# A change to a kernel

A Trainium2 kernel in Tile for eight cores. Each change is traced through the code before it is run; then its result is given, and at the end why.

## The inputs

From the reference program:

~~~python
D_MODEL = 2048
BATCH = 1
SEQ = 512
DEPTH = 1
GRID_W = 64
CTX_LEN = 256
HG_HEADS = 8
HG_DK = 128
HG_DV = 128
HG_WIDTH = HG_HEADS * HG_DV
HG_CHUNK = 32
ATT_HEADS = 8
ATT_KV_HEADS = 2
HEAD_DIM = 128
ATT_WIDTH = ATT_HEADS * HEAD_DIM
WINDOW = 128
ATT_BLOCK = 128
ROPE_THETA = 10000.0
D_MIX = HG_WIDTH + ATT_WIDTH
HG_COLS = 3 * HG_HEADS * HG_DK + 2 * HG_HEADS * HG_DV
ATT_COLS = (ATT_HEADS + 2 * ATT_KV_HEADS) * HEAD_DIM
IN_COLS = HG_COLS + ATT_COLS
D_FF = ((8 * D_MODEL + 3 * 256 - 1) // (3 * 256)) * 256
N_MOD = 6
RMS_EPS = 1e-6
NEG_INF = -1e30
LB_SLACK = 1.0
kernel_name = "hymba_style_hgrn2_window_gqa_dit_block"
_drawn_inputs = setup_float32
def setup_float32(seed: int = 0) -> dict:
    key = jax.random.key(0)
    ks = jax.random.split(key, 17)
    nrm = lambda k, shape, s: s * jax.random.normal(k, shape, jnp.float32)
    hg_lb = nrm(ks[9], (DEPTH + 1, 2, HG_HEADS * HG_DK), 0.1).at[DEPTH].add(LB_SLACK)
    return {
        "x": nrm(ks[0], (BATCH, SEQ, D_MODEL), 1.0),
        "c": nrm(ks[1], (BATCH, D_MODEL), 1.0),
        "ctx": nrm(ks[2], (BATCH, CTX_LEN, D_MODEL), 1.0),
        "c_ctx": nrm(ks[3], (D_MODEL,), 1.0),
        "w_mod": nrm(ks[4], (DEPTH, D_MODEL, N_MOD * D_MODEL), 0.5 * D_MODEL ** -0.5),
        "b_mod": nrm(ks[5], (DEPTH, N_MOD * D_MODEL), 0.01),
        "norm_mix_g": 1.0 + nrm(ks[6], (DEPTH, D_MODEL), 0.05),
        "norm_ffn_g": 1.0 + nrm(ks[7], (DEPTH, D_MODEL), 0.05),
        "w_in": nrm(ks[8], (DEPTH, D_MODEL, IN_COLS), D_MODEL ** -0.5),
        "hg_lb": hg_lb,
        "hg_norm_g": 1.0 + nrm(ks[10], (DEPTH, HG_DV), 0.05),
        "q_norm_g": 1.0 + nrm(ks[11], (DEPTH, HEAD_DIM), 0.05),
        "k_norm_g": 1.0 + nrm(ks[12], (DEPTH, HEAD_DIM), 0.05),
        "attn_sink": nrm(ks[13], (DEPTH, ATT_HEADS), 1.0),
        "w_out": nrm(ks[14], (DEPTH, D_MIX, D_MODEL), D_MIX ** -0.5),
        "w_gate_up": nrm(ks[15], (DEPTH, D_MODEL, 2 * D_FF), D_MODEL ** -0.5),
        "w_down": nrm(ks[16], (DEPTH, D_FF, D_MODEL), D_FF ** -0.5),
    }
def setup_float32(seed=0):
    import zlib
    import numpy as np
    out = dict(_drawn_inputs(seed))
    spreads = {}
    factors = {'ctx': 4.188,
     'b_mod': 5.477,
     'norm_mix_g': 5.85,
     'norm_ffn_g': 3.647,
     'hg_norm_g': 6.611,
     'q_norm_g': 8.0,
     'k_norm_g': 8.0,
     'attn_sink': 8.0}
    for name, (base, spread) in spreads.items():
        noise = np.random.default_rng([zlib.crc32(name.encode()), seed]).standard_normal(out[name].shape)
        drawn = base * np.exp(spread * noise) if base else spread * noise
        out[name] = __import__('jax').numpy.asarray(drawn.astype(out[name].dtype))
    for name, factor in factors.items():
        out[name] = (out[name] * factor).astype(out[name].dtype)
    return out
def setup_inputs():
    return {k: jnp.asarray(v).astype(jnp.bfloat16) for k, v in setup_float32(0).items()}
~~~

## The kernel

This version passes the check below. Parts that the changes do not touch are left out, as marked.

~~~python
import numpy as np
import concourse.bass as bass
from concourse import mybir
BF = mybir.dt.bfloat16
F32 = mybir.dt.float32
U8 = mybir.dt.uint8
ALU = mybir.AluOpType
ACTF = mybir.ActivationFunctionType
AX = mybir.AxisListType.X
ALL = [list(range(8))]
EPS = 1e-6
def input_shard_spec():
# ... lines 13 to 40 left out
def _consts():
# ... lines 42 to 47 left out
    ident = (s == t).astype(np.float32)
# ... lines 49 to 52 left out
def kernel(tc, ins, outs):
# ... lines 54 to 67 left out
    wd_d = ins["w_down"][0]
    bmod = ins["b_mod"][0]
    from contextlib import ExitStack
    with ExitStack() as st:
        E = st.enter_context
        big = E(tc.tile_pool(name="big", bufs=1))
        sm = E(tc.tile_pool(name="sm", bufs=1))
        K = 1024
        def B(name, shape, dt, off, **kw):
            return big.tile(shape, dt, name=name, offset=int(off), **kw)
        def R2(name, shape, dt, off):
            return big.tile(shape, dt, name=name, tag="r_" + name, bufs=2, offset=int(off))
        def S2(name, shape, dt):
            return sm.tile(shape, dt, name=name, tag="s_" + name, bufs=2)
        Wf = B("Wf", [128, 2, 16, 128], BF, 0)
        Wi = B("Wi", [128, 16, 128], BF, 8 * K)
        Waq = B("Waq", [128, 16, 128], BF, 12 * K)
        Wqg = B("Wqg", [128, 2, 16, 128], BF, 16 * K)
        Wkv = [B("Wkv0", [128, 8, 512], BF, 24 * K), B("Wkv1", [128, 8, 512], BF, 96 * K)]
        hTl = B("hTl", [128, 16, 512], BF, 32 * K)
# ... lines 88 to 90 left out
        HB = 104 * K
        tt = B("tt", [128, 2, 768], F32, HB)
        lf = B("lf", [128, 2, 768], F32, HB + 6 * K)
        pc = B("pc", [128, 2, 800], F32, HB + 12 * K)
        ek = B("ek", [128, 2, 768], F32, HB + 19 * K)
        eq = B("eq", [128, 2, 512], F32, HB + 25 * K)
        kinv = B("kinv", [128, 2, 768], BF, HB + 29 * K)
        qdec = B("qdec", [128, 2, 512], BF, HB + 32 * K)
        kiT = B("kiT", [128, 2, 6, 128], BF, HB + 34 * K)
        CG = B("CG", [128, 4, 2, 2, 32], F32, HB + 37 * K)
        SG = B("SG", [128, 4, 2, 2, 32], F32, HB + 39 * K)
        kv_all = B("kv_all", [128, 8, 2, 96], BF, HB + 41 * K)
        scm = B("scm", [128, 2, 512], BF, HB + 45 * K)
        qsb = B("qsb", [128, 512], F32, HB + 47 * K)
        x1g_all = [B("x1ga0", [128, 8, 2, 258], BF, 153 * K), B("x1ga1", [128, 8, 2, 256], BF, 162 * K)]
        mg_h = [B(f"mg_h{h}", [128, 8, 256], BF, (170 + 4 * h) * K) for h in range(2)]
        mg_a = [B(f"mg_a{h}", [128, 8, 256], BF, (178 + 4 * h) * K) for h in range(2)]
        wA = B("wA", [128, 16, 256], BF, 0)
# ... lines 109 to 116 stand in the diff
        nc.sync.dma_start(xs[0:64, :], x[bass.ds(pid * 64, 64), :])
        nc.scalar.dma_start(xs[64:96, :], ctx[:, :])
        cc_in = sm.tile([128, 2, 16], BF, name="cc_in")
        nc.scalar.dma_start(cc_in[:, 0, :], ins["c"][0].rearrange("(p j) -> p j", p=128))
        nc.scalar.dma_start(cc_in[:, 1, :], ins["c_ctx"].rearrange("(p j) -> p j", p=128))
        identf = sm.tile([128, 128], F32, name="identf")
        nc.scalar.dma_start(identf[:], cst_d[:, 0:128])
        def wmload(chunk):
            t = big.tile([128, 16, 256], BF, name=f"wm{chunk}", tag="wm", bufs=3, offset=80 * K)
            nc.sync.dma_start(t[:], wmod[:, :, bass.ds(pid * 256 + chunk * 2048, 256)])
            return t
        def wload(g):
            o = pid * 128 + col_src[g]
            dst = Wf[:, g] if g < 2 else Wi[:] if g == 2 else Waq[:] if g == 3 else Wqg[:, g - 4]
# ... lines 131 to 133 left out
        def gate(ap):
            k_ = ngate[0]
            ngate[0] += 1
            nc.sync.dma_start(scr[0:1, k_:k_ + 1], ap)
# ... lines 138 to 148 left out
        ident = sm.tile([128, 128], BF, name="ident")
        nc.vector.tensor_copy(ident[:], identf[:])
        ones_r = sm.tile([128, 1], BF, name="ones_r")
        nc.vector.memset(ones_r[:], 1.0)
        one_row = sm.tile([1, 128], BF, name="one_row")
# ... lines 154 to 161 left out
        ps1 = E(tc.tile_pool(name="ps1", bufs=1, space=bass.MemoryType.PSUM))
        PB = 2048
        def mm(shape=[128, 512], name="mm"):
            return ps1.tile(shape, F32, name=name, tag="mm", bufs=2, offset=2 * PB)
        def tr(shape, name="tr", dt=BF):
            return ps1.tile(shape, dt, name=name, tag="tr", bufs=2, offset=0)
        shared = [modall[:], xg_c[:], xg_l[:, :, 0:8, :], xg_l[:, :, 8:16, :], mg_a[0][:], mg_a[1][:], mg_h[0][:], mg_h[1][:], shf_all[:],
                  x1g_all[0][:, :, :, 0:256], x1g_all[1][:], ssq_all[0][:], ssq_all[1][:]]
        cm1 = tc.collective(replica_groups=ALL, shared_outs=[modall[:], xg_c[:], xg_l[:], kv_all[:], mg_a[0][:], mg_a[1][:], mg_h[0][:], mg_h[1][:], shf_all[:],
                            x1g_all[0][:], x1g_all[1][:], ssq_all[0][:], ssq_all[1][:]], sems=len(shared) + 1)
        cc1 = cm1.__enter__()
        S = cc1.sems
        nsem = [0]
        def ag(dst, src, pat, cc=None, sems=None, a2a=False):
            if cc is None:
                sem = S[nsem[0]]
                nsem[0] += 1
                cc = cc1
            else:
                sem = sems.pop(0)
            cc.remote_dma_broadcast_einops(dst, src, remote_sem=sem, **{"rearrange" if a2a else "repeat": pat})
            cc.wait_inc(sem, 16, acquire=[dst])
        def POW(ap, p=128, f=1):
            nc.gpsimd.tensor_tensor(ap, ap, mhalf[0:p, :].broadcast_to((p, f)), op=ALU.pow)
# ... lines 186 to 193 left out
        scc = sm.tile([128, 2, 16], BF, name="scc")
# ... lines 195 to 232 left out
        hng = sm.tile([128, 1], F32, name="hng")
# ... lines 234 to 238 left out
        kt = sm.tile([96, 2, 2, 2, 32], F32, name="kt")
# ... lines 240 to 247 left out
        msk = sm.tile([128, 2, 512], U8, name="msk")
# ... lines 249 to 255 left out
        def guload(dst, col, n):
            nc.sync.dma_start(dst, wgu_d[:, :, bass.ds(GUC + col, n)])
# ... lines 258 to 261 left out
        for lc, src, sl in ((1, xhc, slice(64, 96)), (0, xhl, slice(0, 64))):
# ... lines 263 to 289 left out
        with tc.manual_schedule(engines={EN.Activation}):
# ... lines 291 to 294 left out
            qoff = (256, 0)
# ... lines 296 to 308 left out
        def rope_mul(src, cg, sg_, n, p):
            ra = R2("ra", [128, 2, 2, 2, 32], F32, 68 * K)
            rb = R2("rb", [128, 2, 2, 2, 32], F32, 70 * K)
            pv = src.rearrange("p q (b w f) -> p q b w f", b=2, w=2)
            nc.vector.tensor_tensor(ra[0:p], pv, cg, op=ALU.mult)
            for w in range(2):
                nc.vector.tensor_tensor(rb[0:p, :, :, w, :], pv[:, :, :, 1 - w, :], sg_[:, :, :, w, :], op=ALU.mult)
            return ra, rb
# ... lines 317 to 320 left out
        for q in range(2):
            sqj = S2("sqj", [128, 128], BF)
# ... lines 323 to 332 left out
        kvb = B("kvb", [96, 4, 128], BF, HB + 32 * K)
        nc.scalar.copy(kvb[:, 2:4, :], pkv[:, 2:4, :])
        rak, rbk = rope_mul(pkv[:, 0:2, :], kt[:, None, 0].broadcast_to((96, 2, 2, 2, 32)), kt[:, None, 1].broadcast_to((96, 2, 2, 2, 32)), 2, 96)
        qrk = R2("qr", [128, 2, 128], F32, 72 * K)
        nc.vector.tensor_tensor(qrk[0:96].rearrange("p q d -> p (q d)"), rak[0:96].rearrange("p q b w f -> p (q b w f)"), rbk[0:96].rearrange("p q b w f -> p (q b w f)"), op=ALU.add)
        for q in range(2):
            nc.vector.tensor_scalar(kvb[:, q, :], qrk[0:96, q, :], ssk[:, q:q + 1], None, op0=ALU.mult)
        pkt = tr([128, 4, 96], name="pkt")
        for q in range(4):
            nc.tensor.transpose(pkt[:, q, :], kvb[:, q, :], ident[0:96, 0:96])
        kvs = B("kvs", [128, 8, 2, 96], BF, 75 * K)
        pkt_v = pkt[:].rearrange("p (w h) t -> p h w t", h=2)
        nc.vector.tensor_copy(kvs[:, 0:4], pkt_v[:, 0:1].broadcast_to((128, 4, 2, 96)))
# ... lines 346 to 353 stand in the diff
        brow = sm.tile([1, 256], BF, name="brow")
        nc.sync.dma_start(brow[:], bmod[bass.ds(pid * 256 + 5 * 2048, 256)][None, :])
        lnh = sm.tile([128, 1], F32, name="lnh")
        nc.gpsimd.memset(lnh[:], float(np.log(0.5)))
        vi = B("vi", [128, 6, 128], BF, 56 * K)
        vv = B("vv", [128, 6, 128], BF, 57.5 * K)
        pic = mm([128, 2, 128], name="pic")
# ... lines 361 to 363 left out
        nc.scalar.copy(vi[:, 0:2, :], pic[:])
        pil = mm([128, 4, 128], name="pil")
        for i in range(4):
            for j in range(16):
                nc.tensor.matmul(pil[:, i, :], hTl[:, j, i * 128:(i + 1) * 128], Wi[:, j, :], start=(j == 0), stop=(j == 15))
        nc.scalar.copy(vi[:, 2:6, :], pil[:])
        for d in range(2):
            M = pc[:, d, 32:32 + 768].rearrange("p (c t) -> p c t", t=64)[:, :, 0:1]
            src = pc[:, d, 1:769] if d == 0 else pc[:, d, 0:768]
            nc.vector.tensor_tensor(lf[:, d, :].rearrange("p (c t) -> p c t", t=64), src.rearrange("p (c t) -> p c t", t=64),
# ... lines 374 to 417 stand in the diff
        vblk = [[0, 1, 2, 3, 4, 5], [2, 3, 4, 5, 0, 1]]
        Wst = [[B(f"Ws{d}{b}", [128, 128], F32, 62 * K + (2 * d + b) * 512) for b in range(2)] for d in range(2)]
# ... lines 420 to 479 stand in the diff
                nc.tensor.matmul(ps_[:, 512:640], ident[:], mbias[:, 0, :], start=False, stop=(n == 3), skip_group_check=True)
            if n < 3:
                nc.tensor.matmul(ps_[:, 512 + (nb - 1) * 128:512 + nb * 128], ident[:], mbias[:, 1, :], start=False, stop=True, skip_group_check=True)
            nt = 2 + nb
            sc = ps_[:, 256:256 + nt * 128]
            mx = sm.tile([128, 2], F32, name=f"mx{n}")
            nc.vector.reduce_max(mx[:, 0:1], sc, axis=AX)
            nc.vector.tensor_scalar(mx[:, 1:2], mx[:, 0:1], nrq[:, n:n + 1], nsink[:, 0:1], op0=ALU.mult, op1=ALU.min)
            P = big.tile([128, 640], BF, name="P", tag="r_P", bufs=4, offset=75 * K)
            sme = sm.tile([128, 4], F32, name=f"sme{n}")
            nc.scalar.activation(P[:, 0:nt * 128], sc, ACTF.Exp, scale=rqk[:, n:n + 1], bias=mx[:, 1:2], accum_out=sme[:, 0:1])
            nc.scalar.activation(sme[:, 1:2], nsink[:, 1:2], ACTF.Exp, bias=mx[:, 1:2])
            Pn[n] = (P, sme)
        def attn_norm(n):
            P, sme = Pn[n]
            nt = 2 + len([b for b in (n - 1, n, n + 1) if 0 <= b < 4])
            nc.vector.tensor_tensor(sme[:, 2:3], sme[:, 0:1], sme[:, 1:2], op=ALU.add)
            nc.vector.reciprocal(sme[:, 3:4], sme[:, 2:3])
            nc.vector.tensor_scalar(P[:, 0:nt * 128], P[:, 0:nt * 128], sme[:, 3:4], None, op0=ALU.mult)
            Pn[n] = P
        def attn_back(n):
# ... lines 501 to 511 stand in the diff
            Pn[n] = PT
        def attn_pv(n):
# ... lines 514 to 553 stand in the diff
            src = (mg_h, mg_a)[part][hf]
            for h in range(2):
# ... lines 556 to 566 stand in the diff
            x1s = R2("x1s", [128, 2, 256], BF, HB + 12 * K)
            x1q = R2("x1q", [128, 2, 256], BF, HB + 14 * K)
            for h in range(2):
# ... lines 570 to 587 stand in the diff
            nc.gpsimd.tensor_tensor(ssq_all[hf][:, 0:2], ssq_all[hf][:, 0:2], ssq_all[hf][:, 2:4], op=ALU.add)
            nc.gpsimd.tensor_tensor(r1[:], ssq_all[hf][:, 0], ssq_all[hf][:, 1], op=ALU.add)
# ... lines 590 to 598 stand in the diff
            nc.scalar.copy(r_[:], pr[:])
# ... lines 600 to 606 stand in the diff
        act_all = [B(f"act{h}", [128, 8, 6, 256], BF, (104 + 24 * h) * K) for h in range(2)]
# ... lines 608 to 629 stand in the diff
        def gate_up(hf, t, mid=None, pre=None):
            if pre:
                pg, pu_ = pre
            else:
                pg = gate_mm(hf, t)
                pu_ = gate_mm(hf, t + 6) if t < 5 else None
            if mid:
                mid()
            g1 = R2("g1", [128, 256], F32, 176 * K)
            gs = R2("gs", [128, 256], BF, 180 * K)
            nc.vector.tensor_tensor(g1[:], pg, rsb[hf][:], op=ALU.mult)
            if t < 5:
                u1 = R2("u1", [128, 256], F32, 178 * K)
                nc.scalar.activation(gs[:], g1[:], ACTF.Silu, bias=bias[:, t:t + 1])
                nc.vector.tensor_tensor(u1[:], pu_, rsb[hf][:], op=ALU.mult)
                nc.vector.scalar_tensor_tensor(act_my[hf][:, t, :], u1[:], bias[:, t + 6:t + 7], gs[:], op0=ALU.add, op1=ALU.mult)
            else:
                u2 = R2("u2", [64, 256], BF, 181 * K)
# ... lines 648 to 654 stand in the diff
            for t in range(6):
                for r in range(8):
                    kp = 128 if t < 5 else 64
                    nc.tensor.matmul(py[:], act_all[hf][0:kp, r, t, o:o + 128], wd[0:kp, r, t, :], start=first, stop=(t == 5 and r == 7))
                    first = False
            y1 = R2("y1", [128, 256], F32, 182 * K)
            nc.vector.tensor_tensor(y1[:], py[:], gtf[:], op=ALU.mult)
            yb = R2("yb", [128, 256], BF, 184 * K)
# ... lines 663 to 711 stand in the diff
        mod2(2)
        gtm = sm.tile([128, 2], F32, name="gtm")
        Gf = sm.tile([128, 2], F32, name="Gf")
        nc.vector.tensor_tensor(gtm[:], pm2[:, 0, :], bcol(2), op=ALU.add)
        nc.vector.tensor_tensor(Gf[:], pm2[:, 1, :], bcol(4), op=ALU.add)
        nc.vector.scalar_tensor_tensor(Gf[:], Gf[:], 1.0, cols[:, 14:16], op0=ALU.add, op1=ALU.mult)
# ... lines 718 to 770 stand in the diff
            for hf in range(2):
                for t in range(6):
                    if hf == 1 or t > 2:
                        gate_up(hf, t)
# ... lines 775 to 783 stand in the diff
~~~

## The check

Each version is built for the chip and then run in the instruction-level simulator with its race detector on. The run must end, and the outputs must be finite and agree with the reference within bounds. A version can fail by a data race, a semaphore race, a deadlock, NaN or inf, wrong values, a read of memory that it has not written, or a refusal by the build. The simulator fills memory that was never written with NaN and refuses most reads of bytes that still belong to an earlier tile. Tile gives a tile its slot at its first write; tiles of one tag take their slots in the order in which the code first writes them, while other ready work may be reordered; a deadlock over slots is found when the kernel is built.

## Change 1, to the kernel above

~~~diff
--- before.py
+++ after.py
@@ -109,8 +109,7 @@
         wB = B("wB", [128, 16, 256], BF, 24 * K)
         wC = B("wC", [128, 16, 256], BF, 8 * K)
         wD = B("wD", [128, 16, 256], BF, 16 * K)
-        wE = B("wE", [128, 16, 256], BF, 32 * K)
-        wF = B("wF", [128, 16, 128], BF, 40 * K)
+        wE = B("wE", [128, 16, 2, 192], BF, 32 * K)
         EN = mybir.EngineType
         E(tc.manual_schedule(engines={EN.SP, EN.Pool}))
         xs = B("xs", [96, 2048], BF, 32 * K)
@@ -346,8 +345,8 @@
         nc.vector.tensor_copy(kvs[:, 4:8], pkt_v[:, 1:2].broadcast_to((128, 4, 2, 96)))
         ag(kv_all[:].rearrange("p r w t -> p r (w t)"), kvs[:].rearrange("p r w t -> p r (w t)"), "R p S f -> S p R f", a2a=True)
         wload(5)
+        gate(kvs[0:1, 0, 0, 0:1])
         wm_gm = wmload(2)
-        gate(kv_all[0:1, 0, 0, 0:1])
         wm_sf = wmload(4)
         xown = sm.tile([128, 4, 256], BF, name="xown")
         nc.sync.dma_start(xown[:], x[:, bass.ds(pid * 256, 256)].rearrange("(n p) c -> p n c", p=128))
@@ -374,44 +373,53 @@
                                     M.broadcast_to((128, 12, 64)), op=ALU.subtract)
             sgn = 1.0 if d == 0 else -1.0
             nc.scalar.activation(ek[:, d, :], lf[:, d, :], ACTF.Exp, scale=-sgn)
-            nc.scalar.activation(eq[:, d, :], lf[:, d, qoff[d]:qoff[d] + 512], ACTF.Exp, scale=sgn, bias=lnh[:])
             nc.vector.scalar_tensor_tensor(kinv[:, d, :], tt[:, d, :], -1.0, ek[:, d, :], op0=ALU.mult, op1=ALU.mult)
         dd = sm.tile([128, 2, 11], F32, name="dd")
         Mall = pc[:, :, 32:32 + 768].rearrange("p d (c t) -> p d c t", t=64)[:, :, :, 0]
         nc.vector.tensor_tensor(dd[:], Mall[:, :, 1:12], Mall[:, :, 0:11], op=ALU.subtract)
         nc.scalar.activation(dd[:], dd[:], ACTF.Exp)
-        wm_hf = wmload(3)
+        E(tc.manual_schedule(engines={EN.PE, EN.DVE, EN.Activation}))
+        def pb(b, shape, name, dt=F32):
+            return ps1.tile(shape, dt, name=name, tag=f"k{b}", bufs=1, offset=b * PB)
+        def pb2(b, shape, name):
+            return ps1.tile(shape, F32, name=name, tag=f"kk{b}", bufs=1, offset=b * PB)
         wo = B("wo", [128, 16, 256], BF, 48 * K)
         nc.sync.dma_start(wo[:], wo_d)
-        guload(wA[:], 0, 256)
-        guload(wB[:], 5632, 256)
         rqk = sm.tile([128, 4], F32, name="rqk")
         nrq = sm.tile([128, 4], F32, name="nrq")
         qTs = B("qTs", [128, 4, 128], BF, 59 * K)
-        def aq_tiles(i2):
-            pl = mm([128, 2, 128], name="pl")
-            for i in range(2):
-                for j in range(16):
-                    nc.tensor.matmul(pl[:, i, :], hTl[:, j, (2 * i2 + i) * 128:(2 * i2 + i + 1) * 128], Waq[:, j, :], start=(j == 0), stop=(j == 15))
+        pls = {}
+        def aq_mm(i2, i, bank):
+            if i == 0:
+                pls[i2] = pb(bank, [128, 2, 128], "pl")
+            for j in range(16):
+                nc.tensor.matmul(pls[i2][:, i, :], hTl[:, j, (2 * i2 + i) * 128:(2 * i2 + i + 1) * 128], Waq[:, j, :], start=(j == 0), stop=(j == 15))
+        def aq_stat(i2):
             sl = slice(2 * i2, 2 * i2 + 2)
             for i in range(2):
                 sqj = S2("sqj", [128, 128], BF)
-                nc.scalar.activation(sqj[:], pl[:, i, :], ACTF.Square, accum_out=rqk[:, 2 * i2 + i:2 * i2 + i + 1])
-            nc.vector.tensor_scalar(rqk[:, sl], rqk[:, sl], 128 * EPS, None, op0=ALU.add)
+                nc.scalar.activation(sqj[:], pls[i2][:, i, :], ACTF.Square, accum_out=rqk[:, 2 * i2 + i:2 * i2 + i + 1])
+            nc.gpsimd.tensor_scalar(rqk[:, sl], rqk[:, sl], 128 * EPS, None, op0=ALU.add)
             POW(rqk[:, sl], 128, 2)
             nc.gpsimd.tensor_scalar(nrq[:, sl], rqk[:, sl], -1.0, None, op0=ALU.mult)
-            ra, rb = rope_mul(pl[:], CG[:, sl], SG[:, sl], 2, 128)
-            qkb = R2("qkb", [128, 2, 128], BF, 74 * K)
+        qkbs = {}
+        def aq_rope(i2):
+            sl = slice(2 * i2, 2 * i2 + 2)
+            ra, rb = rope_mul(pls[i2][:], CG[:, sl], SG[:, sl], 2, 128)
+            qkb = R2("qkb", [128, 2, 128], BF, 74.5 * K)
             nc.vector.tensor_tensor(qkb[:].rearrange("p q d -> p (q d)"), ra[:].rearrange("p q b w f -> p (q b w f)"), rb[:].rearrange("p q b w f -> p (q b w f)"), op=ALU.add)
-            pk = tr([128, 2, 128], name="pk2")
+            qkbs[i2] = qkb
+        def aq_T(i2):
+            sl = slice(2 * i2, 2 * i2 + 2)
+            pk = pb(0, [128, 2, 128], "pk2", BF)
             for i in range(2):
-                nc.tensor.transpose(pk[:, i, :], qkb[:, i, :], ident[:])
+                nc.tensor.transpose(pk[:, i, :], qkbs[i2][:, i, :], ident[:])
             nc.vector.tensor_copy(qTs[:, sl, :], pk[:])
         def v_tiles():
             vTc = B("vTc", [128, 768], BF, 60 * K)
-            nc.scalar.copy(vTc[:, 0:256].rearrange("p (r t) -> p r t", r=8), kv_all[:, :, 1, 64:96])
-            nc.vector.tensor_copy(vTc[:, 256:768].rearrange("p (r t) -> p r t", r=8), kv_all[:, :, 1, 0:64])
-            pk = tr([128, 6, 128], name="pkv6")
+            nc.gpsimd.tensor_copy(vTc[:, 0:256].rearrange("p (r t) -> p r t", r=8), kv_all[:, :, 1, 64:96])
+            nc.gpsimd.tensor_copy(vTc[:, 256:768].rearrange("p (r t) -> p r t", r=8), kv_all[:, :, 1, 0:64])
+            pk = pb(0, [128, 6, 128], "pkv6", BF)
             for b in range(6):
                 nc.tensor.transpose(pk[:, b, :], vTc[:, b * 128:(b + 1) * 128], ident[:])
             nc.scalar.copy(vv[:], pk[:])
@@ -420,60 +428,111 @@
         Rb = [B(f"Rb{d}", [128, 8, 128], BF, (64 + 2 * d) * K) for d in range(2)]
         order = [list(range(12)), list(range(11, -1, -1))]
         def kin_T(d):
-            pk = tr([128, 6, 128], name="pkT")
+            pk = pb(d, [128, 6, 128], "pkT", BF)
             for b in range(6):
                 nc.tensor.transpose(pk[:, b, :], kinv[:, d, b * 128:(b + 1) * 128], ident[:])
             nc.vector.tensor_copy(kiT[:, d, :, :], pk[:])
-        def u_group(grp):
-            pu2 = [ps1.tile([128, 2, 2, 128], F32, name="pu", tag=f"pu{h_}", bufs=1, offset=(6 + h_) * PB) for h_ in range(2)]
+        pus = {}
+        def u_mm(grp, bank):
+            pu2 = pus[grp] = [pb(bank + h_, [128, 2, 2, 128], "pu") for h_ in range(2)]
             for d in range(2):
                 for u in range(4):
                     c = order[d][grp * 4 + u]
                     blk, half = c // 2, c % 2
                     nc.tensor.matmul(pu2[half][:, d, u // 2, :], kiT[half * 64:half * 64 + 64, d, blk, :], vi[half * 64:half * 64 + 64, vblk[d][blk], :], start=True, stop=True)
+        def u_steps(grp):
             for u in range(4):
                 for d in range(2):
-                    u_step(grp, d, u, pu2)
+                    u_step(grp, d, u, pus[grp])
         def u_step(grp, d, u, pu2):
-            if True:
-                sidx = grp * 4 + u
-                c = order[d][sidx]
-                pu_u = pu2[c % 2][:, d, u // 2, :]
-                cur, prev = Wst[d][sidx % 2], Wst[d][(sidx + 1) % 2]
-                if sidx == 0:
-                    nc.vector.tensor_copy(cur[:], pu_u)
-                    return
-                dc = dd[:, d, c - 1:c] if d == 0 else dd[:, d, c:c + 1]
-                if sidx >= 4:
-                    lc = c - 4 if d == 0 else c
+            sidx = grp * 4 + u
+            c = order[d][sidx]
+            pu_u = pu2[c % 2][:, d, u // 2, :]
+            cur, prev = Wst[d][sidx % 2], Wst[d][(sidx + 1) % 2]
+            if sidx == 0:
+                nc.vector.tensor_copy(cur[:], pu_u)
+                return
+            dc = dd[:, d, c - 1:c] if d == 0 else dd[:, d, c:c + 1]
+            if sidx >= 4:
+                lc = c - 4 if d == 0 else c
+                if d == 0:
                     nc.scalar.activation(Rb[d][:, lc, :], prev[:], ACTF.Copy, scale=dc)
-                if sidx < 11:
-                    nc.vector.scalar_tensor_tensor(cur[:], prev[:], dc, pu_u, op0=ALU.mult, op1=ALU.add)
-        kin_T(0)
-        kin_T(1)
-        u_group(0)
-        aq_tiles(0)
-        u_group(1)
-        aq_tiles(1)
-        v_tiles()
-        u_group(2)
-        def mt(shape=[128, 512], name="mt"):
-            return ps1.tile(shape, F32, name=name, tag="mt", bufs=2, offset=2 * PB)
-        def tr1(shape, name="tr1", dt=BF):
-            return ps1.tile(shape, dt, name=name, tag="tr1", bufs=1, offset=0)
-        pq = mt(name="pq")
-        for j in range(16):
-            nc.tensor.matmul(pq[:], Wqg[:, 0, j, :], hTl[:, j, :], start=(j == 0), stop=(j == 15))
-        nc.scalar.activation(qsb[:], pq[:], ACTF.Tanh, scale=0.5)
-        nc.vector.scalar_tensor_tensor(qsb[:], qsb[:], 1.0, pq[:], op0=ALU.add, op1=ALU.mult)
-        for d in range(2):
-            (nc.vector if d == 0 else nc.gpsimd).tensor_tensor(qdec[:, d, :], qsb[:], eq[:, d, :], op=ALU.mult)
-        oaT = sm.tile([128, 512], BF, name="oaT")
+                else:
+                    nc.gpsimd.tensor_scalar(Rb[d][:, lc, :], prev[:], dc, None, op0=ALU.mult)
+            if sidx < 11:
+                nc.vector.scalar_tensor_tensor(cur[:], prev[:], dc, pu_u, op0=ALU.mult, op1=ALU.add)
+        def q_mm(hf, bank):
+            ts = slice(hf * 256, hf * 256 + 256)
+            pq = pb(bank, [128, 256], "pq")
+            for j in range(16):
+                nc.tensor.matmul(pq[:], Wqg[:, 0, j, :], hTl[:, j, ts], start=(j == 0), stop=(j == 15))
+            return pq
+        def q_post(hf, pq):
+            ts = slice(hf * 256, hf * 256 + 256)
+            nc.scalar.activation(qsb[:, ts], pq[:], ACTF.Tanh, scale=0.5)
+            nc.vector.scalar_tensor_tensor(qsb[:, ts], qsb[:, ts], 1.0, pq[:], op0=ALU.add, op1=ALU.mult)
+            nc.gpsimd.tensor_tensor(qdec[:, 1, ts], qsb[:, ts], eq[:, 1, ts], op=ALU.mult)
+            nc.vector.tensor_tensor(qdec[:, 0, ts], qsb[:, ts], eq[:, 0, ts], op=ALU.mult)
+        thg = B("thg", [128, 512], F32, HB + 6 * K)
+        sg = sm.tile([128, 512], BF, name="sg")
+        def g_mm(hf, bank):
+            ts = slice(hf * 256, hf * 256 + 256)
+            pgt = pb(bank, [128, 256], "pgt")
+            for j in range(16):
+                nc.tensor.matmul(pgt[:], Wqg[:, 1, j, :], hTl[:, j, ts], start=(j == 0), stop=(j == 15))
+            nc.scalar.activation(thg[:, ts], pgt[:], ACTF.Tanh, scale=0.5)
+            return pgt
+        def g_post(hf, pgt):
+            ts = slice(hf * 256, hf * 256 + 256)
+            nc.vector.scalar_tensor_tensor(sg[:, ts], thg[:, ts], 1.0, pgt[:], op0=ALU.add, op1=ALU.mult)
+        def intra(hf, bank):
+            ts = slice(hf * 256, hf * 256 + 256)
+            psc = pb(bank, [128, 2, 256], "psc")
+            for d in range(2):
+                for i in range(2):
+                    o = qoff[d] + (2 * hf + i) * 128
+                    nc.tensor.matmul(psc[:, d, i * 128:(i + 1) * 128], kinv[:, d, o:o + 128], qdec[:, d, (2 * hf + i) * 128:(2 * hf + i + 1) * 128], start=True, stop=True)
+            nc.vector.copy_predicated(scm[:, :, ts], msk[:, :, ts], psc[:])
+        def out_T(hf, bank):
+            poT = pb(bank, [128, 256], "poT")
+            for i in range(2):
+                for d in range(2):
+                    nc.tensor.matmul(poT[:, i * 128:(i + 1) * 128], vi[:, 2 + 2 * hf + i, :], scm[:, d, (2 * hf + i) * 128:(2 * hf + i + 1) * 128], start=(d == 0 and i == 0), stop=False, skip_group_check=True)
+            for u in range(4):
+                for d in range(2):
+                    lc = 4 * hf + u
+                    nc.tensor.matmul(poT[:, u * 64:(u + 1) * 64], Rb[d][:, lc, :], qdec[:, d, lc * 64:(lc + 1) * 64], start=False, stop=True, skip_group_check=True)
+            return poT
+        o1 = B("o1", [128, 512], F32, HB + 2 * K)
+        ohT = [sm.tile([128, 256], BF, name=f"ohT{h}") for h in range(2)]
+        oaT = [sm.tile([128, 256], BF, name=f"oaT{h}") for h in range(2)]
+        rTs = [sm.tile([128, 2], F32, name=f"rT{h}") for h in range(2)]
+        def ro_sq(hf, poT):
+            osq = B(f"osq{hf}", [128, 256], BF, HB + 4 * K + hf * 512)
+            nc.scalar.activation(osq[:], poT[:], ACTF.Square)
+            return osq
+        def ro_ss(hf, osq, bank):
+            pss = pb(bank, [128, 2], "pss")
+            for i in range(2):
+                nc.tensor.matmul(pss[:, i:i + 1], osq[:, i * 128:(i + 1) * 128], ones_r[:], start=True, stop=True)
+            nc.vector.tensor_scalar(rTs[hf][:], pss[:], 1.0 / 128, EPS, op0=ALU.mult, op1=ALU.add)
+            POW(rTs[hf][:], 128, 2)
+        def ro_o1(hf, poT):
+            ts = slice(hf * 256, hf * 256 + 256)
+            nc.vector.scalar_tensor_tensor(o1[:, ts], poT[:], hng[:], sg[:, ts], op0=ALU.mult, op1=ALU.mult)
+        def spread(dst, src, i):
+            nc.tensor.matmul(dst, src[:, i:i + 1].broadcast_to((128, 128)), identf[:], start=True, stop=True)
+        def ro_half(hf, bank):
+            rso = pb(bank, [128, 256], "rso")
+            for i in range(2):
+                spread(rso[:, i * 128:(i + 1) * 128], rTs[hf], i)
+            ts = slice(hf * 256, hf * 256 + 256)
+            nc.vector.tensor_tensor(ohT[hf][:], o1[:, ts], rso[:], op=ALU.mult)
         Pn = {}
-        def attn_front(n):
+        def attn_front(n, bank):
             kb = [b for b in (n - 1, n, n + 1) if 0 <= b < 4]
             nb = len(kb)
-            ps_ = ps1.tile([128, 1024], F32, name="ps_", tag=f"s{n % 2}", bufs=1, offset=(4 if n % 2 == 0 else 6) * PB)
+            ps_ = pb2(bank, [128, 1024], "ps_")
             nc.tensor.matmul(ps_[:, 256:512].rearrange("p (r t) -> p r t", r=8), qTs[:, n, :], kv_all[:, :, 0, 64:96], start=True, stop=True)
             nc.tensor.matmul(ps_[:, 512:512 + nb * 128].rearrange("p (r t) -> p r t", t=64), qTs[:, n, :], kv_all[:, 2 * kb[0]:2 * kb[-1] + 2, 0, 0:64], start=True, stop=False, skip_group_check=True)
             if n > 0:
@@ -501,11 +560,11 @@
             kb = [b for b in (n - 1, n, n + 1) if 0 <= b < 4]
             nt = 2 + len(kb)
             P = Pn[n]
-            pp = tr1([128, 5, 128], name="pp")
+            pp = pb(0, [128, 5, 128], "pp", BF)
             for b in range(nt):
                 nc.tensor.transpose(pp[:, b, :], P[:, b * 128:(b + 1) * 128], ident[:])
             PT = R2("PT", [128, 5, 128], BF, 72 * K)
-            if n != 2:
+            if n % 2 == 0:
                 nc.vector.tensor_copy(PT[:, 0:nt, :], pp[:, 0:nt, :])
             else:
                 nc.scalar.copy(PT[:, 0:nt, :], pp[:, 0:nt, :])
@@ -514,40 +573,15 @@
             kb = [b for b in (n - 1, n, n + 1) if 0 <= b < 4]
             nt = 2 + len(kb)
             PT = Pn[n]
-            po = mt([128, 128], "po")
+            po = pb(1, [128, 128], "po")
             for b in range(nt):
                 vb = b if b < 2 else 2 + kb[b - 2]
                 nc.tensor.matmul(po[:], vv[:, vb, :], PT[:, b, :], start=(b == 0), stop=(b == nt - 1))
+            dst = oaT[n // 2][:, (n % 2) * 128:(n % 2) * 128 + 128]
             if n % 2:
-                nc.scalar.copy(oaT[:, n * 128:(n + 1) * 128], po[:])
+                nc.scalar.copy(dst, po[:])
             else:
-                nc.vector.tensor_copy(oaT[:, n * 128:(n + 1) * 128], po[:])
-        attn_front(0)
-        attn_norm(0)
-        pgt = mt(name="pgt")
-        for j in range(16):
-            nc.tensor.matmul(pgt[:], Wqg[:, 1, j, :], hTl[:, j, :], start=(j == 0), stop=(j == 15))
-        for d in range(2):
-            psc = tr1([128, 4, 128], "psc", F32) if d == 0 else mt([128, 4, 128], name="psc")
-            for i in range(4):
-                o = qoff[d] + i * 128
-                nc.tensor.matmul(psc[:, i, :], kinv[:, d, o:o + 128], qdec[:, d, i * 128:(i + 1) * 128], start=True, stop=True)
-            nc.vector.copy_predicated(scm[:, d, :], msk[:, d, :], psc[:].rearrange("p a b -> p (a b)"))
-        thg = B("thg", [128, 512], F32, HB + 6 * K)
-        sg = sm.tile([128, 512], BF, name="sg")
-        nc.scalar.activation(thg[:], pgt[:], ACTF.Tanh, scale=0.5)
-        nc.vector.scalar_tensor_tensor(sg[:], thg[:], 1.0, pgt[:], op0=ALU.add, op1=ALU.mult)
-        attn_front(1)
-        def spread(dst, src, i):
-            nc.tensor.matmul(dst, src[:, i:i + 1].broadcast_to((128, 128)), identf[:], start=True, stop=True)
-        o1 = B("o1", [128, 512], F32, HB + 2 * K)
-        ohT = sm.tile([128, 512], BF, name="ohT")
-        def ro_half(hf):
-            rso = mt([128, 256], name="rso")
-            for i in range(2):
-                spread(rso[:, i * 128:(i + 1) * 128], rT, 2 * hf + i)
-            ts = slice(hf * 256, hf * 256 + 256)
-            nc.vector.tensor_tensor(ohT[:, ts], o1[:, ts], rso[:], op=ALU.mult)
+                nc.vector.tensor_copy(dst, po[:])
         x1b = sm.tile([128, 2, 2, 256], BF, name="x1b")
         rsb = []
         def out_part(hf, px1, part):
@@ -556,11 +590,6 @@
                 for k_ in range(8):
                     nc.tensor.matmul(px1[:, h, :], wo[:, part * 8 + k_, h * 128:(h + 1) * 128], src[:, k_, :],
                                      start=(part == 0 and h == 0 and k_ == 0), stop=(part == 1 and k_ == 7), skip_group_check=True)
-        def out_proj(hf):
-            px1 = mt([128, 2, 256], name=f"px1{hf}")
-            out_part(hf, px1, 0)
-            out_part(hf, px1, 1)
-            return px1
         def x1_post(hf, px1):
             ts = slice(hf * 256, hf * 256 + 256)
             x1T = R2("x1T", [128, 2, 256], F32, HB + 8 * K)
@@ -570,18 +599,19 @@
                 nc.vector.scalar_tensor_tensor(x1T[:, h, :], px1[:, h, :], gtm[:, h:h + 1], xTo[:, h, ts], op0=ALU.mult, op1=ALU.add)
                 nc.scalar.activation(x1s[:, h, :], x1T[:, h, :], ACTF.Copy, scale=Gf[:, h:h + 1])
             ag(x1g_all[hf][:, :, :, 0:256], x1s[:], "R p h t -> S p R h t")
+            x1s_[hf] = x1s
             nc.scalar.activation(x1q[:], x1T[:], ACTF.Square)
             return x1T, x1q
         def x1_ssq(hf, x1T, x1q):
-            pq_ = tr1([128, 2], "pq_", F32)
+            pq_ = pb(0, [128, 2], "pq_")
             for i in range(2):
                 for h in range(2):
                     nc.tensor.matmul(pq_[:, i:i + 1], x1q[:, h, i * 128:(i + 1) * 128], ones_r[:], start=(h == 0), stop=(h == 1))
             ssq_s = R2("ssq_s", [128, 2], F32, HB + 16 * K)
             nc.vector.tensor_copy(ssq_s[:], pq_[:])
             ag(ssq_all[hf][:], ssq_s[:], "R p t -> S p R t")
-            nc.vector.tensor_copy(x1b[:, hf], x1T[:])
         r1s = {}
+        x1s_ = {}
         def rstd_a(hf):
             r1 = sm.tile([128, 2], F32, name=f"r1{hf}")
             nc.gpsimd.tensor_tensor(ssq_all[hf][:, 0:4], ssq_all[hf][:, 0:4], ssq_all[hf][:, 4:8], op=ALU.add)
@@ -590,9 +620,11 @@
             nc.gpsimd.tensor_scalar(r1[:], r1[:], 1.0 / 2048, EPS, op0=ALU.mult, op1=ALU.add)
             POW(r1[:], 128, 2)
             r1s[hf] = r1
+        def x1_bf(hf, x1T):
+            nc.gpsimd.tensor_copy(x1b[:, hf], x1T[:])
         def rstd(hf):
             r1 = r1s[hf]
-            pr = ps1.tile([128, 256], F32, name="pr", tag="pr", bufs=1, offset=PB)
+            pr = pb(1, [128, 256], "pr")
             for i in range(2):
                 spread(pr[:, i * 128:(i + 1) * 128], r1, i)
             r_ = B(f"rsb{hf}", [128, 256], F32, (74 + hf) * K)
@@ -600,7 +632,7 @@
             rsb.append(r_)
         x1tok = B("x1tok", [128, 4, 256], BF, 72 * K)
         def x1_tok(n):
-            px = tr1([128, 2, 128], name="px2")
+            px = pb(n % 2, [128, 2, 128], "px2", BF)
             for h in range(2):
                 nc.tensor.transpose(px[:, h, :], x1b[:, n // 2, h, (n % 2) * 128:(n % 2) * 128 + 128], ident[:])
             nc.vector.tensor_copy(x1tok[:, n, :], px[:].rearrange("p a b -> p (a b)"))
@@ -608,22 +640,25 @@
         y_all = [B(f"y{n}", [128, 8, 256], BF, (56 + 4 * n) * K) for n in range(4)]
         act_my = [B(f"actm{h}", [128, 6, 256], BF, (170 + 3 * h) * K) for h in range(2)]
         bias = sm.tile([128, 11], F32, name="bias")
+        ffb = [6, 7, 2, 3]
+        ffn_ = [0]
         def fft(shape, name):
-            return ps1.tile(shape, F32, name=name, tag="ff", bufs=6, offset=2 * PB)
-        def wcol(t):
-            if t < 5:
-                return ((wA, wC, wE)[t // 2], (t % 2) * 128)
+            n_ = ffn_[0]
+            ffn_[0] += 1
+            return pb(ffb[n_] if n_ < 4 else (5, 6, 7, 2, 3, 4)[(n_ - 4) % 6], shape, name)
+        def wcol(kt, t):
             if t == 5:
-                return (wE, 128)
-            u = t - 6
-            return (wB, u * 128) if u < 2 else (wD, (u - 2) * 128) if u < 4 else (wF, 0)
+                return wE[:, kt, :, 128:192]
+            if t in (4, 10):
+                return wE[:, kt, t // 10, 0:128]
+            w_, o_ = ((wA, wC)[t // 2], (t % 2) * 128) if t < 4 else ((wB, wD)[(t - 6) // 2], (t % 2) * 128)
+            return w_[:, kt, o_:o_ + 128]
         def gate_mm(hf, tt_):
             xa = x1g_all[hf]
             n = 257 if hf == 0 else 256
             dst = fft([128, n], f"pg{tt_ % 2}")
-            w_, o_ = wcol(tt_)
             for kt in range(16):
-                nc.tensor.matmul(dst[:], w_[:, kt, o_:o_ + 128], xa[:, kt // 2, kt % 2, 0:n], start=(kt == 0), stop=(kt == 15))
+                nc.tensor.matmul(dst[:], wcol(kt, tt_), xa[:, kt // 2, kt % 2, 0:n], start=(kt == 0), stop=(kt == 15))
             if hf == 0:
                 nc.vector.tensor_copy(bias[:, tt_:tt_ + 1], dst[:, 256:257])
             return dst[:, 0:256]
@@ -648,7 +683,7 @@
                 nc.scalar.activation(gs[0:64, :], g1[0:64, :], ACTF.Silu, bias=bias[0:64, 5:6])
                 nc.scalar.activation(u2[:], g1[64:128, :], ACTF.Identity, bias=bias[64:128, 5:6])
                 nc.vector.tensor_tensor(act_my[hf][0:64, 5, :], gs[0:64, :], u2[:], op=ALU.mult)
-        def down(n, cc, T):
+        def down(n, cc, T, wd):
             hf, o = n // 2, (n % 2) * 128
             py = fft([128, 256], "py")
             first = True
@@ -663,49 +698,65 @@
             nc.vector.tensor_tensor(yb[:], y1[:], x1tok[:, n, :], op=ALU.add)
             ag(y_all[n][:], yb[:], "R p c -> S p R c", cc, T)
             nc.sync.dma_start(out[0, n * 128:(n + 1) * 128, :].rearrange("p (r c) -> p r c", r=8), y_all[n][:])
-        E(tc.manual_schedule(engines={EN.PE, EN.DVE, EN.Activation}))
-        poT = ps1.tile([128, 512], F32, name="poT", tag="o", bufs=1, offset=PB)
-        for i in range(4):
-            for d in range(2):
-                nc.tensor.matmul(poT[:, i * 128:(i + 1) * 128], vi[:, 2 + i, :], scm[:, d, i * 128:(i + 1) * 128], start=(d == 0 and i == 0), stop=False, skip_group_check=True)
-        for s_ in range(8):
-            for d in range(2):
-                lc = s_ if d == 0 else 7 - s_
-                nc.tensor.matmul(poT[:, lc * 64:(lc + 1) * 64], Rb[d][:, lc, :], qdec[:, d, lc * 64:(lc + 1) * 64], start=False, stop=True, skip_group_check=True)
-        osq = B("osq", [128, 512], BF, HB + 4 * K)
-        nc.scalar.activation(osq[:], poT[:], ACTF.Square)
-        pss = tr1([128, 4], "pss", F32)
-        for i in range(4):
-            nc.tensor.matmul(pss[:, i:i + 1], osq[:, i * 128:(i + 1) * 128], ones_r[:], start=True, stop=True)
-        rT = sm.tile([128, 4], F32, name="rT")
-        nc.vector.tensor_scalar(rT[:], pss[:], 1.0 / 128, EPS, op0=ALU.mult, op1=ALU.add)
-        POW(rT[:], 128, 4)
-        nc.vector.scalar_tensor_tensor(o1[:], poT[:], hng[:], sg[:], op0=ALU.mult, op1=ALU.mult)
+        kin_T(0)
+        for d in range(2):
+            nc.scalar.activation(eq[:, d, :], lf[:, d, qoff[d]:qoff[d] + 512], ACTF.Exp, scale=(1.0, -1.0)[d], bias=lnh[:])
+        aq_mm(0, 0, 2)
+        kin_T(1)
+        u_mm(0, 6)
+        u_mm(1, 4)
+        aq_mm(0, 1, 2)
+        u_steps(0)
+        aq_stat(0)
+        pq0 = q_mm(0, 3)
+        u_steps(1)
+        u_mm(2, 6)
+        q_post(0, pq0)
+        u_steps(2)
+        pgt0 = g_mm(0, 4)
+        intra(0, 5)
+        aq_rope(0)
+        aq_mm(1, 0, 3)
+        aq_mm(1, 1, 3)
+        poT0 = out_T(0, 1)
+        osq = ro_sq(0, poT0)
+        g_post(0, pgt0)
+        aq_T(0)
+        ro_ss(0, osq, 5)
+        ro_o1(0, poT0)
+        attn_front(0, 6)
+        v_tiles()
+        ro_half(0, 5)
+        ag(mg_h[0][:], ohT[0][:], "R p t -> S p R t")
+        gate(ohT[0][0:1, 0:1])
+        wm_hf = wmload(3)
+        attn_norm(0)
+        attn_front(1, 4)
+        pq1 = q_mm(1, 2)
         attn_back(0)
         attn_norm(1)
-        pm2 = ps1.tile([128, 3, 2], F32, name="pm2", tag="pm2", bufs=1, offset=PB)
+        attn_pv(0)
+        attn_back(1)
+        px = pb(6, [128, 2, 256], "px10")
+        pm2 = pb(7, [128, 3, 2], "pm2")
         def mod2(kind):
             wmt = (wm_gm, wm_sf, wm_hf)[kind]
             for h in range(2):
                 for j in range(16):
                     nc.tensor.matmul(pm2[:, kind, h:h + 1], wmt[:, j, h * 128:(h + 1) * 128], scc[:, 0, j:j + 1], start=(j == 0), stop=(j == 15))
         mod2(0)
-        ro_half(0)
-        ag(mg_h[0][:], ohT[:, 0:256], "R p t -> S p R t")
-        attn_pv(0)
-        attn_back(1)
-        ro_half(1)
+        attn_pv(1)
+        ag(mg_a[0][:], oaT[0][:], "R p t -> S p R t")
+        gate(oaT[0][0:1, 128:129])
+        guload(wA[:], 0, 256)
+        q_post(1, pq1)
+        out_part(0, px, 0)
+        intra(1, 4)
+        pgt1 = g_mm(1, 2)
         mod2(1)
-        attn_pv(1)
-        ag(mg_a[0][:], oaT[:, 0:256], "R p t -> S p R t")
-        ag(mg_h[1][:], ohT[:, 256:512], "R p t -> S p R t")
-        gate(mg_h[0][0:1, 0, 0:1])
-        gate(mg_a[0][0:1, 0, 0:1])
-        px = mt([128, 2, 256], name="px10")
-        out_part(0, px, 0)
         xTo = sm.tile([128, 2, 512], BF, name="xTo")
         for h in range(2):
-            pxo = tr1([128, 4, 128], name="px")
+            pxo = pb(0, [128, 4, 128], "px", BF)
             for n in range(4):
                 nc.tensor.transpose(pxo[:, n, :], xown[:, n, h * 128:(h + 1) * 128], ident[:])
             nc.vector.tensor_copy(xTo[:, h, :], pxo[:].rearrange("p a b -> p (a b)"))
@@ -718,53 +769,67 @@
         nc.vector.tensor_tensor(shf_my[:], pm2[:, 2, :], bcol(3), op=ALU.add)
         ag(shf_all[:], shf_my[:], "R p f -> S p R f")
         out_part(0, px, 1)
-        x1a = x1_post(0, px)
-        wm_gf = wmload(5)
-        gate(x1g_all[0][0:1, 0, 0, 0:1])
+        x1a, x1q0 = x1_post(0, px)
+        gate(x1s_[0][0:1, 0, 0:1])
+        guload(wB[:], 5632, 256)
+        poT1 = out_T(1, 5)
+        osq = ro_sq(1, poT1)
+        g_post(1, pgt1)
+        aq_stat(1)
+        aq_rope(1)
+        x1_ssq(0, x1a, x1q0)
+        rstd_a(0)
+        ro_ss(1, osq, 4)
+        ro_o1(1, poT1)
+        aq_T(1)
+        attn_front(2, 2)
+        ro_half(1, 4)
+        ag(mg_h[1][:], ohT[1][:], "R p t -> S p R t")
+        gate(ohT[1][0:1, 0:1])
+        guload(wC[:], 256, 256)
         nc.vector.tensor_copy(x1g_all[0][:, :, :, 256], shf_all[:])
-        guload(wC[:], 256, 256)
-        attn_front(2)
-        attn_front(3)
+        x1_bf(0, x1a)
         attn_norm(2)
+        attn_front(3, 4)
+        pg00 = gate_mm(0, 0)
+        attn_back(2)
         attn_norm(3)
-        gtf = sm.tile([128, 256], F32, name="gtf")
-        pgf = mt([128, 256], "pgf")
-        for j in range(16):
-            nc.tensor.matmul(pgf[:], scc[:, 0, j:j + 1].broadcast_to((128, 128)), wm_gf[:, j, :], start=(j == 0), stop=False)
-        nc.tensor.matmul(pgf[:], one_row[:], brow[:], start=False, stop=True)
-        nc.scalar.copy(gtf[:], pgf[:])
-        attn_back(2)
-        pg00 = gate_mm(0, 0)
+        pg01 = gate_mm(0, 1)
         attn_pv(2)
         attn_back(3)
+        attn_pv(3)
+        ag(mg_a[1][:], oaT[1][:], "R p t -> S p R t")
+        gate(oaT[1][0:1, 128:129])
+        guload(wD[:], 5632 + 256, 256)
+        guload(wE[:, :, 0, :], 512, 192)
+        guload(wE[:, :, 1, :], 5632 + 512, 192)
+        wm_gf = wmload(5)
         pu00 = gate_mm(0, 6)
-        attn_pv(3)
-        ag(mg_a[1][:], oaT[:, 256:512], "R p t -> S p R t")
-        x1_ssq(0, *x1a)
-        rstd_a(0)
-        gate(mg_a[1][0:1, 0, 0:1])
-        guload(wD[:], 5632 + 256, 256)
-        guload(wE[:, :, 0:192], 512, 192)
-        guload(wE[:, :, 192:256], 5632 + 640, 64)
-        guload(wF[:], 5632 + 512, 128)
-        def mid():
-            rstd(0)
-            mid.px = out_proj(1)
-            for hf in range(2):
-                nc.vector.memset(act_my[hf][64:128, 5, :], 0.0)
-        gate_up(0, 0, mid, (pg00, pu00))
-        px = mid.px
-        x1a = x1_post(1, px)
-        gate(x1g_all[1][0:1, 0, 0, 0:1])
-        wd = B("wd", [128, 8, 6, 256], BF, 80 * K)
-        for r in range(8):
-            nc.sync.dma_start(wd[:, r, 0:5, :], wd_d[704 * r:704 * r + 640, :].rearrange("(t p) c -> p t c", p=128))
-        nc.sync.dma_start(wd[0:64, :, 5, :], wd_d.rearrange("(r f) c -> f r c", f=704)[640:704])
-        gate_up(0, 1)
-        gate_up(0, 2)
-        x1_ssq(1, *x1a)
+        pu01 = gate_mm(0, 7)
+        rstd(0)
+        px = pb(4, [128, 2, 256], "px11")
+        out_part(1, px, 0)
+        out_part(1, px, 1)
+        for hf in range(2):
+            nc.gpsimd.memset(act_my[hf][64:128, 5, :], 0.0)
+        x1b_, x1q1 = x1_post(1, px)
+        gate(x1s_[1][0:1, 0, 0:1])
+        gate_up(0, 0, None, (pg00, pu00))
+        gate_up(0, 1, None, (pg01, pu01))
+        pg02 = gate_mm(0, 2)
+        x1_ssq(1, x1b_, x1q1)
         rstd_a(1)
+        x1_bf(1, x1b_)
+        pu02 = gate_mm(0, 8)
+        gate_up(0, 2, None, (pg02, pu02))
         cm1.__exit__(None, None, None)
+        gtf = sm.tile([128, 256], F32, name="gtf")
+        def gate_ffn():
+            pgf = pb(1, [128, 256], "pgf")
+            for j in range(16):
+                nc.tensor.matmul(pgf[:], scc[:, 0, j:j + 1].broadcast_to((128, 128)), wm_gf[:, j, :], start=(j == 0), stop=False)
+            nc.tensor.matmul(pgf[:], one_row[:], brow[:], start=False, stop=True)
+            nc.scalar.copy(gtf[:], pgf[:])
         sh2 = [act_all[0][:], act_all[1][:]] + [y_all[n][:] for n in range(4)]
         with tc.collective(replica_groups=ALL, shared_outs=sh2, sems=8) as cc2:
             T = list(cc2.sems)
@@ -775,9 +840,14 @@
                     if hf == 0 and t > 1:
                         x1_tok(t - 2)
                     if hf == 0 and t == 5:
+                        gate_ffn()
                         rstd(1)
+                        wd = B("wd", [128, 8, 6, 256], BF, 80 * K)
+                        for r in range(8):
+                            nc.sync.dma_start(wd[:, r, 0:5, :], wd_d[704 * r:704 * r + 640, :].rearrange("(t p) c -> p t c", p=128))
+                        nc.sync.dma_start(wd[0:64, :, 5, :], wd_d.rearrange("(r f) c -> f r c", f=704)[640:704])
                     if t in (2, 5):
                         p = t // 3
                         ag(act_all[hf][:, :, 3 * p:3 * p + 3, :], act_my[hf][:, 3 * p:3 * p + 3, :], "R p t c -> S p R t c", cc2, T)
             for n in range(4):
-                down(n, cc2, T)
+                down(n, cc2, T, wd)
~~~

### Trace

1. Hunks in order:
   - wE and wF merge into `wE [128,16,2,192]` at 32K.
   - The gate moves from kv_all to kvs, ahead of `wmload(2)`.
   - eq's Exp moves later. `manual_schedule` for PE, DVE and Activation moves up. PSUM helpers `pb` (tag k0..k7) and `pb2` (tag kk) appear. q, g, intra, out_T and ro split into halves, aq and u into smaller functions, with explicit banks.
   - qkb moves from 74K to 74.5K. vTc, part of Rb, the rqk add, x1b and the act_my memset go to Pool.
   - ohT, oaT and rT become per-half tiles.
   - FFN banks come from `ffb` and a rotation. `wcol(kt, t)` returns slices.
   - The call sequence is reordered, gates read local sources, and pgf and wd move into the second collective.

2. wE size: 16·2·192·2 = 12288 bytes, so 32K to 44K, equal to the old 8K + 4K. `guload(wE[:, :, 0, :], 512, 192)` brings gate columns 512..703, and plane 1 brings 5632+512..703. t=4 gives plane `4 // 10` = 0, columns 0:128; t=10 gives plane 1. t=5 reads `wE[:, kt, :, 128:192]`, 2·64 = 128 columns: gate on rows 0..63, up on rows 64..127. `gate_up` reads `g1[64:128, :]` as up, so the order agrees. t=8 gives wD at 0 and t=6 gives wB at 0. The stationary operand now has two free dims at one partition step, which the Trainium skill's SBUF page allows as element steps.

3. Do the one-slot k tags ever need a release that lies later in program order? Banks by hand:
   - k2: pl0 (last read `aq_rope(0)`), pq1 (read `q_post(1)`), pgt1 (read `g_post(1)`), kk2 in `attn_front(2, 2)`, then pu00.
   - k3: pq0 (`q_post(0)`), pl1 (`aq_rope(1)`), kk2's upper bank, pu01.
   - k4/k5: u group 1 (`u_steps(1)`), pgt0 and psc0, pss0, rso0, kk4 for n=1, psc1 in 4, poT1 in 5, pss1 and rso1 in 4, kk4 for n=3, px11 in 4, pg02 in 5.
   - k6/k7: u groups 0 and 2, kk6, px10 in 6 and pm2 in 7, pg00 in 6 and pg01 in 7.
   
   In each chain the last read is printed before the next first write. `u_mm(2, 6)` follows `u_steps(0)`, and pg01 follows the bcol reads of pm2. With all five engines in program order, every edge points forward, so no slot cycle forms.

4. FFN rotation: n_=0..3 give 6, 7, 2, 3. n_=4 gives 5 (pg02), 5 gives 6 (pu02), 6 and 7 give 7 and 2 (t=3), 8 and 9 give 3 and 4 (t=4), 10 gives 5 (t=5). Does pu02 overwrite pg00 in bank 6? `gate_up(0, 0, None, (pg00, pu00))` precedes `gate_mm(0, 8)`. Bank 4 last held px11, read by `x1_post(1, px)`. Banks 0 and 1 serve x1_tok, pgf and pr, each evacuated before the next.

5. Accumulation bits. The skill's PSUM page says a first matmul clears the bits of its whole bank, not the data. In poT only d=0, i=0 starts: i=0, d=1 adds, i=1, d=0 finds bits clear and overwrites, and d=1 adds. Rb products then add on set bits. pl's two groups and pss's two groups run one after the other, so clearing bits loses nothing. u_mm sends half 0 to one bank and half 1 to the next, so row tiles stay in different banks.

6. State order. For d=1, sidx 4..11 gives c = 7..0 and lc = c; for d=0, lc = c-4 = 0..7. `out_T(0, 1)` needs lc 0..3 of both; all twelve steps precede it. `Rb[1]` on Pool reads prev and dc from SBUF, so no PSUM operand is involved. The next write of that Wst buffer is ordered behind it by Tile.

7. eq: moved after `kin_T(0)`, reading lf at HB+6K..12K. thg takes HB+6K..8K. The first thg write is in `g_mm(0, 4)`, later on the same in-order Activation. o1 (HB+2K..4K) and osq (HB+4K, +512) lie over tt, whose printed reader, kinv, is earlier. scale is 1 and -1 with lnh as before.

8. qkb: two slots of 512 bytes, 74.5K..75K and 75K..75.5K. PT's two slots end at 72K+2560 = 74.5K, so PT no longer touches it. Does slot 1 meet P slot 0 (75K..76.25K)? P0's last read is `attn_back(0)`, before `aq_rope(1)`; qkb's read in `aq_T(1)` precedes `attn_front(2, 2)`. kvs at 75K..78K is last read by its ag and the gate, both early. Tile's release orders this. rsb0 at 74K is written in `rstd(0)`, after PT and P are done.

9. Pool changes. aq_stat adds to rqk, which Activation's accumulator wrote in SBUF. vTc reads kv_all in SBUF, x1_bf reads x1T. The memset of `act_my[hf][64:128, 5, :]` lies over mg_h; it is written after both `out_part(1, ...)` calls, the last printed readers. None of them has a PSUM operand.

10. Removed gates: each only held SP back. Are consumers still ordered? `out_part` reads mg buffers whose `cc.wait_inc(sem, 16, acquire=[dst])` remains in ag. Loads now start earlier: wA over Wf, wB over Wkv0, wC over Wi and Waq, wD over Wqg, wE over hTl. The last Waq read is `aq_mm(1, 1, 3)`, and the last Wqg and hTl read is `g_mm(1, 2)`; both precede those loads, so they wait through tile release.

11. Gate count rises from 6 to 7 in the printed calls; scr's width is in the left-out lines, so nothing is concluded. All gated elements are bf16 `[1,1]`, as the former ones were.

12. wm slots: wm5 is loaded after `mod2(0)`, `mod2(1)` and `mod2(2)` in program order, so all three slots free themselves ahead of it. `down(..., wd)` receives it bound. brow and one_row exist before.

13. First reads: the attention for n=2,3 uses rqk, nrq and qTs halves from `aq_stat(1)` and `aq_T(1)`, both before `attn_front(2, 2)`. `x1g_all[0][..., 256]` is copied before `gate_mm(0, 0)`. gtm, Gf and xTo precede `x1_post(0, px)`. vv is written in `v_tiles()` before `attn_pv(0)`. x1b halves precede x1_tok. rsb[0] precedes `gate_up(0, 0)`. Nothing is read unwritten in the printed lines.

14. The number of ag calls is unchanged in cm1; only the order differs, identically on every core, with each semaphore still taken once. cc2's order is act, act, act, act, then four y: eight, equal to `sems=8`.

15. No fault follows from the printed lines. The riskiest new access is qkb slot 1 beneath P slot 0, closed by `attn_back(0)` standing before `aq_rope(1)`; next is the two-dim stationary slice for t=5. The unseen width of scr and the builder's view of that slice remain the residue of doubt. The forecast is a pass.

Verdict before the run: it passes the check (chance of passing: 77 in 100).

### Result

The version was refused by the build.

~~~text
AssertionError: matmul: the stationary operand (lhsT) lowers to [[6144, 128], [192, 2], [1, 64]], which must be a [K, M] pattern with exactly one free dimension (got 3 dims including the partition dim); slice or rearrange lhsT so its free dims merge (the compiler back end: "RHS AP can only have one free dimension")
~~~

## Trying a fix

The build refuses a stationary operand with two free dims, `[192, 2]` and `[1, 64]`; the ISA build allows one. Row pitch 6144 is 16·2·192, so the tile is `wE`. The operand is `wE[:, kt, :, 128:192]`, which `wcol` returns for t == 5: 64 gate columns, then 64 up columns 192 elements further on. The new planes set it off; formerly `wE` held both blocks adjacently at 128:256. One repair is to make the 128 columns one run without changing their order, since `gate_up` takes gate from rows 0..63 and up from rows 64..127. A flat row of 384 does so: gate 512..703 at 0:192, up 5632+640..703 at 192:256, up 5632+512..639 at 256:384. The merged tile stays, and t = 4, 5, 10 read at 0, 128 and 256. Other printed stationary slices need one free dim.

~~~diff
--- before.py
+++ after.py
@@ -110,5 +110,5 @@
         wC = B("wC", [128, 16, 256], BF, 8 * K)
         wD = B("wD", [128, 16, 256], BF, 16 * K)
-        wE = B("wE", [128, 16, 2, 192], BF, 32 * K)
+        wE = B("wE", [128, 16, 384], BF, 32 * K)
         EN = mybir.EngineType
         E(tc.manual_schedule(engines={EN.SP, EN.Pool}))
@@ -648,8 +648,6 @@
             return pb(ffb[n_] if n_ < 4 else (5, 6, 7, 2, 3, 4)[(n_ - 4) % 6], shape, name)
         def wcol(kt, t):
-            if t == 5:
-                return wE[:, kt, :, 128:192]
-            if t in (4, 10):
-                return wE[:, kt, t // 10, 0:128]
+            if t in (4, 5, 10):
+                return wE[:, kt, (t - 4) * 128 % 512:(t - 4) * 128 % 512 + 128] if t < 10 else wE[:, kt, 256:384]
             w_, o_ = ((wA, wC)[t // 2], (t % 2) * 128) if t < 4 else ((wB, wD)[(t - 6) // 2], (t % 2) * 128)
             return w_[:, kt, o_:o_ + 128]
@@ -802,6 +800,7 @@
         gate(oaT[1][0:1, 128:129])
         guload(wD[:], 5632 + 256, 256)
-        guload(wE[:, :, 0, :], 512, 192)
-        guload(wE[:, :, 1, :], 5632 + 512, 192)
+        guload(wE[:, :, 0:192], 512, 192)
+        guload(wE[:, :, 192:256], 5632 + 640, 64)
+        guload(wE[:, :, 256:384], 5632 + 512, 128)
         wm_gf = wmload(5)
         pu00 = gate_mm(0, 6)
~~~

Each `wcol` result is now 128 adjacent columns, one free dim, and the three loads fill all 384 columns with the same weights as before the change. The size stays 12288 bytes at 32K. One more load on SP adds no new wait for a tile's bytes, because all three follow the same release of `hTl`. The remaining risk is a second fault that the refusal hid: the unprinted width of `scr` for seven gates, or a slot or race fault in the new order. Chance of passing: 77 in 100.

The patched version passed the check.

The pass confirms that a flat `wE` row with three loads is accepted and that the rest of change 1 holds in the simulator; the patched version was not run on a chip. The patch cures the fault for the check. It gives up the two-plane layout and its two-load form: the second load of 192 columns is split into one of 64 and one of 128. "The ISA build" is loose: the refusal is an assertion of the kernel's build, which quotes the compiler back end. `% 512` changes nothing for t = 4 and 5.

## Why change 1 failed

The rule comes from the message: a stationary operand must be a `[K, M]` pattern whose free dims merge into one. Two dims with counts above 1 merge only if the outer step equals the inner step times the inner count; here the outer step is 192 and the inner run is 64. Before the change every `w_[:, kt, o_:o_ + 128]` was a single run within one `kt` row, so the rule was met whichever tile was chosen.

On a chip. The build refuses this version, so no program exists and nothing reaches a chip.

The trace in hindsight. Step 2 met the exact operand and wrote that it "now has two free dims at one partition step, which the Trainium skill's SBUF page allows as element steps". That page says how a compute operand's later dims are addressed along a partition; how many of them a given instruction accepts is a separate question. The stationary operand's own limit was never tested. Step 15 named the slice as a residue of doubt, yet the verdict was a pass. The printed code gave a hint: the replaced layout loaded the 64 up columns next to the gate columns, with `guload(wE[:, :, 192:256], 5632 + 640, 64)`.

Step 10 also erred in saying "Loads now start earlier" of `wA` and `wB`. Their `guload` calls stood right after the load of `wo`; in the changed version `wA` is issued behind `gate(oaT[0][0:1, 128:129])` and `wB` behind `gate(x1s_[0][0:1, 0, 0:1])`, so both come later in SP's order. That slip has no part in the refusal.

The patched version passed with the other hunks as they stood, so the doubt over the width of `scr` in steps 11 and 15 hid no fault that the check sees. Step 11's count of 7 printed gates, against 6 before, is right.

To carry over. When a change to a weight tile's layout alters the slice passed as `lhsT` of a matmul without a DoubleRow `perf_mode`, write out its step and count pairs and check that the free dims merge into one; the build refuses such a stationary operand that is left with two, even where the element order is right.
